# A change to a kernel

A Trainium2 kernel in Tile. Each change is traced through the code before it is run; then its result is given, and at the end why.

## The inputs

From the reference program:

~~~python
D_MODEL = 1024
BATCH = 1
SEQ = 512
DEPTH = 2
GRID_W = 64
CTX_LEN = 256
QBLOCK = 128
ROPE_THETA = 10000.0
NORM_EPS = 1e-6
NEG_INF = -1e30
DIFF_HEADS = 4
DIFF_QK_DIM = 32
DIFF_V_DIM = 64
SWA_Q_HEADS = 4
SWA_KV_HEADS = 2
SWA_HEAD_DIM = 64
WINDOW = 128
MLA_HEADS = 4
MLA_Q_RANK = 192
MLA_KV_RANK = 128
MLA_NOPE_DIM = 64
MLA_ROPE_DIM = 32
MLA_V_DIM = 64
GQA_Q_HEADS = 4
GQA_KV_HEADS = 2
GQA_HEAD_DIM = 64
FFN_DIM = 2816
CONV_WIDTH = 3
N_MOD = 6
DIFF_COLS = 4 * DIFF_HEADS * DIFF_QK_DIM + DIFF_HEADS * DIFF_V_DIM
SWA_COLS = (SWA_Q_HEADS + 2 * SWA_KV_HEADS) * SWA_HEAD_DIM
MLA_COLS = MLA_Q_RANK + MLA_KV_RANK + MLA_ROPE_DIM
GQA_COLS = (GQA_Q_HEADS + 2 * GQA_KV_HEADS) * GQA_HEAD_DIM
IN_COLS = DIFF_COLS + SWA_COLS + MLA_COLS + GQA_COLS
MIX_WIDTH = (DIFF_HEADS * DIFF_V_DIM + SWA_Q_HEADS * SWA_HEAD_DIM
             + MLA_HEADS * MLA_V_DIM + GQA_Q_HEADS * GQA_HEAD_DIM)
kernel_name = "hybrid_head_group_diffusion_trunk"
def setup_inputs(seed: int = 0) -> dict:
    key = jax.random.key(seed)
    keys = iter(jax.random.split(key, 32))
    L, D = DEPTH, D_MODEL
    def normal(shape, scale):
        return jax.random.normal(next(keys), shape, jnp.float32) * scale
    def gain(shape):
        return 1.0 + normal(shape, 0.05)
    return {
        "x": normal((BATCH, SEQ, D), 1.0),
        "c": normal((BATCH, D), 1.0),
        "ctx": normal((BATCH, CTX_LEN, D), 1.0),
        "c_ctx": normal((D,), 1.0),
        "w_mod": normal((L, D, N_MOD * D), 0.5 * D ** -0.5),
        "b_mod": normal((L, N_MOD * D), 0.01),
        "g_mix_pre": gain((L, D)),
        "g_mix_post": gain((L, D)),
        "g_ffn_pre": gain((L, D)),
        "g_ffn_post": gain((L, D)),
        "w_in": normal((L, D, IN_COLS), D ** -0.5),
        "diff_lam_q1": normal((L, DIFF_QK_DIM), 0.1),
        "diff_lam_k1": normal((L, DIFF_QK_DIM), 0.1),
        "diff_lam_q2": normal((L, DIFF_QK_DIM), 0.1),
        "diff_lam_k2": normal((L, DIFF_QK_DIM), 0.1),
        "diff_g_sub": gain((L, DIFF_V_DIM)),
        "swa_sink": normal((L, SWA_Q_HEADS), 1.0),
        "mla_g_q": gain((L, MLA_Q_RANK)),
        "mla_g_kv": gain((L, MLA_KV_RANK)),
        "mla_w_uq": normal((L, MLA_Q_RANK, MLA_HEADS * (MLA_NOPE_DIM + MLA_ROPE_DIM)), MLA_Q_RANK ** -0.5),
        "mla_w_ukv": normal((L, MLA_KV_RANK, MLA_HEADS * (MLA_NOPE_DIM + MLA_V_DIM)), MLA_KV_RANK ** -0.5),
        "gqa_g_q": gain((L, GQA_HEAD_DIM)),
        "gqa_g_k": gain((L, GQA_HEAD_DIM)),
        "w_out": normal((L, MIX_WIDTH, D), MIX_WIDTH ** -0.5),
        "ffn_w_up": normal((L, D, 2 * FFN_DIM), D ** -0.5),
        "ffn_conv_w": normal((L, CONV_WIDTH, 2 * FFN_DIM), CONV_WIDTH ** -0.5),
        "ffn_conv_b": normal((L, 2 * FFN_DIM), 0.01),
        "ffn_w_down": normal((L, FFN_DIM, D), FFN_DIM ** -0.5),
    }
def setup_inputs(seed=0):
    import zlib
    import numpy as np
    out = dict(_drawn_inputs(seed))
    spreads = {}
    factors = {'g_mix_pre': 2.896,
     'g_ffn_post': 2.824,
     'diff_lam_k1': 3.392,
     'diff_lam_q2': 6.309,
     'diff_lam_k2': 8.0,
     'diff_g_sub': 13.042,
     'swa_sink': 64.0,
     'mla_g_q': 8.0,
     'mla_g_kv': 6.954,
     'gqa_g_q': 8.0,
     'gqa_g_k': 8.0,
     'ffn_conv_b': 8.0}
    for name, (base, spread) in spreads.items():
        noise = np.random.default_rng([zlib.crc32(name.encode()), seed]).standard_normal(out[name].shape)
        drawn = base * np.exp(spread * noise) if base else spread * noise
        out[name] = jnp.asarray(drawn.astype(out[name].dtype))
    for name, factor in factors.items():
        out[name] = (out[name] * factor).astype(out[name].dtype)
    return out
~~~

## The kernel

This version passes the check below. Parts that the changes do not touch are left out, as marked.

~~~python
import math
from contextlib import ExitStack
import numpy as np
import concourse.bacc as bacc
import concourse.bass as bass
import concourse.tile as tile
from concourse import mybir
from concourse.bass_utils import run_bass_kernel_spmd
F32 = mybir.dt.float32
F32R = mybir.dt.float32r
AF = mybir.ActivationFunctionType
ALU = mybir.AluOpType
AX = mybir.AxisListType
PSUM = bass.MemoryType.PSUM
DRAM = bass.MemoryType.DRAM
P = 128
D = 1024
KD = D // P
S = 512
C = 256
T = S + C
GAP = 2
L = 2
FFN = 2816
NF = FFN // P
# ... lines 26 to 39 left out
def _in_cols():
# ... lines 41 to 57 left out
    vs = list(range(o1 + 384, o1 + 512)) + list(range(o3 + 384, o3 + 512))
# ... lines 59 to 73 left out
PC_LAYER = {}
# ... lines 75 to 80 left out
def _tables():
    pos = np.arange(S)
# ... lines 83 to 108 left out
def host_arrays(inp):
    f = {k: np.asarray(v) for k, v in inp.items()}
# ... lines 111 to 113 left out
    a["cv"] = np.broadcast_to(np.stack([f["c"][0], f["c_ctx"]])[None], (P, 2, D))
    tiles, (vd, vs) = _in_cols()
    wi = f["w_in"]
    a["win"] = np.stack([_ktiles(_take(wi, t)) for t in tiles], 1)
    a["winv"] = np.stack([_ktiles(_take(wi, t)) for t in (vd, vs)], 1)
    a["xn"] = np.concatenate([f["x"][0], f["ctx"][0]], 0).reshape(T // P, P, D)
    a["ct"] = np.stack([f["c"][0], f["c_ctx"]], 1).reshape(KD, P, 2).transpose(1, 0, 2)
    wm = f["w_mod"][0][:, :2 * D].reshape(KD, P, 2, 4, 256).transpose(3, 1, 0, 2, 4)
    a["wm0"] = wm[:, :, :, ::-1].reshape(4, P, KD, 512)
    wk = f["w_mod"][0].reshape(D, 6, D)[:, [2, 4, 3]].reshape(KD, P, 6, 512)
    a["wmk"] = wk.transpose(2, 1, 0, 3)
    a["wmod"] = f["w_mod"].reshape(L, D, 6, KD, P).transpose(0, 2, 3, 4, 1)
# ... lines 126 to 133 left out
    a["wout"] = f["w_out"].reshape(L, KD, P, D)
    a["wup"] = _ktiles(f["ffn_w_up"].reshape(L, D, 2 * NF, P).transpose(0, 2, 1, 3))
    a["wdn"] = f["ffn_w_down"].reshape(L, NF, P, D)
# ... lines 137 to 142 left out
    for l in range(L):
# ... lines 144 to 150 left out
        put("cb", l, _col(f["ffn_conv_b"][l]))
        put("gsub", l, f["diff_g_sub"][l][r % 64])
        put("gq", l, f["gqa_g_q"][l][d64])
        put("gk", l, f["gqa_g_k"][l][d64])
        mq = np.ones((P, 2), np.float32)
        mq[:, 0] = f["mla_g_q"][l][:128]
        mq[:64, 1] = f["mla_g_q"][l][128:]
        put("mq", l, mq)
        put("mkv", l, f["mla_g_kv"][l])
        put("sink", l, np.broadcast_to(f["swa_sink"][l][None], (P, 4)))
    a["pc"] = pc
    lam = np.stack([f["diff_lam_q1"], f["diff_lam_k1"], f["diff_lam_q2"], f["diff_lam_k2"]], 1)
    a["lam"] = np.broadcast_to(lam[None], (P,) + lam.shape)
    a["rope"], a["mask"], a["sel"] = _tables()
    a["ident"] = np.eye(P, dtype=np.float32)
    return {k: np.ascontiguousarray(v) for k, v in a.items()}
def _rot_cols_mla():
    out = []
    for half in range(2):
        for h in range(4):
            for ax in range(2):
                for i in range(8):
                    out.append(h * 96 + ax * 16 + half * 8 + i)
    return out
I32 = mybir.dt.int32
PB, PP = (5, 5), (3, 3)
ORDER = ("DQ0 DK0 Vd DQ1 late SK d0 ahead mask DK1 + SQ0 d1 GK Vs + d2 s0 + d3 GQ1 SQ1 + GQ0 s1 + s2 lam g0 + "
# ... lines 178 to 183 stand in the diff
        self.c = [pool.tile([P, KD, C + GAP], F32R, tag="hc", name="hc") for _ in range(2)]
    def seg(self, part, k, o, n):
        return self.x[part][:, k, o:o + n] if o < S else self.c[part][:, k, GAP + o - S:GAP + o - S + n]
    def gapped(self, part, k):
        return self.c[part][:, k]
class Prog:
    def __init__(self, tc, I, out, dump=None):
        self.tc, self.nc, self.I, self.out = tc, tc.nc, I, out
        self.dump = dump or {}
        self.ps = {}
    def pcc(self, l, name, j=0, n=1):
        o, _ = PC_LAYER[name]
        return self.pc[l][:, o + j:o + j + n]
    def split(self, src, hi, lo, eng):
        self.nc.scalar.activation(out=hi, in_=src, func=AF.Copy)
        n = src.shape[-1]
        step = 256 if eng is self.nc.gpsimd and len(src.shape) == 2 else n
        for o in range(0, n, step):
            c = slice(o, min(n, o + step)) if step < n else slice(None)
            a, b, d = (src[:, c], hi[:, c], lo[:, c]) if step < n else (src, hi, lo)
            eng.tensor_tensor(out=d, in0=a, in1=b.bitcast(F32), op=ALU.subtract)
    def weights(self, src, cols, pool=None, tags=("wh", "wl"), bufs=2, eng=None, raw="wr"):
        nc = self.nc
        raw = (self.wp if raw == "wr" else pool).tile([P, 1024], F32, tag=raw, bufs=3 if raw == "wr" else 2, name="wr")
        self.gate = nc.sync.dma_start(out=raw[:, :cols], in_=src)
        hi = (pool or self.wp).tile([P, 1024], F32R, tag=tags[0], bufs=bufs, name="wh")
        lo = (pool or self.wp).tile([P, 1024], F32R, tag=tags[1], bufs=bufs, name="wl")
        self.split(raw[:, :cols], hi[:, :cols], lo[:, :cols], eng or nc.gpsimd)
        return hi, lo
    def mm3(self, ps, lh, ll, rh, rl, first, last):
        mm = self.nc.tensor.matmul
        mm(ps, lh, rh, start=first, stop=False)
        mm(ps, lh, rl, start=False, stop=False)
        mm(ps, ll, rh, start=False, stop=last)
    def bank(self, tag):
        return self.ps[tag][0].tile([P, 512], F32, tag=tag, bufs=self.ps[tag][1], name=tag)
    def psum(self, st, name, **tags):
        p = st.enter_context(self.tc.tile_pool(name=name, bufs=1, space=PSUM, reuse_waits="tile"))
        self.ps.update({k: (p, v) for k, v in tags.items()})
    def wide(self, name, tag="A"):
        p, n = self.ps[tag]
        return p.tile([P, 1024], F32, tag=tag, bufs=n, name=name)
    def rsqrt(self, ss, n, inv):
        nc = self.nc
        v, y, w = (self.sp.tile([P, 12], F32, tag=t, bufs=2, name=t)[:, :n] for t in ("rs_v", "rs_y", "rs_w"))
        nc.vector.tensor_scalar(out=v, in0=ss, scalar1=inv, scalar2=EPS, op0=ALU.mult, op1=ALU.add)
        nc.vector.tensor_scalar(out=y.bitcast(I32), in0=v.bitcast(I32), scalar1=-0.5, scalar2=float(0x5F3759DF),
                                op0=ALU.mult, op1=ALU.add)
        nc.vector.tensor_scalar(out=v, in0=v, scalar1=-0.5, scalar2=None, op0=ALU.mult)
        for _ in range(3):
            if n == 1:
                nc.vector.scalar_tensor_tensor(out=w, in0=y, scalar=y, in1=v, op0=ALU.mult, op1=ALU.mult)
            else:
                nc.vector.tensor_tensor(out=w, in0=y, in1=y, op=ALU.mult)
                nc.vector.tensor_tensor(out=w, in0=w, in1=v, op=ALU.mult)
            nc.vector.scalar_tensor_tensor(out=y, in0=w, scalar=1.5, in1=y, op0=ALU.add, op1=ALU.mult)
        return y
    def bcast(self, cols, nt, tag):
        ps = self.bank(tag)
# ... lines 243 to 245 left out
    def run(self):
        tc, nc, I = self.tc, self.nc, self.I
        with ExitStack() as st:
            cp = st.enter_context(tc.tile_pool(name="const", bufs=1))
# ... lines 250 to 253 left out
            self.wp = st.enter_context(tc.tile_pool(name="wp", bufs=2))
            self.hp = st.enter_context(tc.tile_pool(name="hp", bufs=2))
            self.sp = st.enter_context(tc.tile_pool(name="small", bufs=2))
            self.dp = st.enter_context(tc.tile_pool(name="dram", bufs=1, space=DRAM))
            self.xs = self.dp.tile([T // P, P, D], F32, name="xs")
            self.ys = [self.dp.tile([KD, P, T], F32, name=f"ys{l}") for l in range(L)]
# ... lines 260 to 262 left out
    def layer(self, l, h):
        self.l, self.nb = l, PB[l]
        tc = self.tc
        tiles = [0, 1, 2, 3] if l == L - 1 else [4, 5, 0, 1, 2, 3]
        with ExitStack() as st:
            with tc.tile_pool(name=f"mixa{l}", bufs=1, reuse_waits="tile") as ma:
                with ExitStack() as s2:
                    self.psum(s2, f"psM{l}", A=2, pj=1, po=1, tp=2)
                    self.mq = s2.enter_context(tc.tile_pool(name=f"mixp{l}", bufs=1, reuse_waits="tile"))
                    if l == 0:
                        with tc.tile_pool(name="pre", bufs=1, reuse_waits="tile") as fp:
                            h = self.start(ma, fp)
                    self.mix(l, h, P * len(tiles), ma)
                self.psum(st, f"psD{l}", dn=2)
                with ExitStack() as s2:
                    self.psum(s2, f"psT{l}", tr=4)
                    h, up = self.wout(l, tiles, ma, s2.enter_context(tc.tile_pool(name=f"wo{l}", bufs=1, reuse_waits="tile")))
            with tc.tile_pool(name=f"ffn{l}", bufs=1, reuse_waits="tile") as fp:
                return self.ffn_main(l, tiles, fp, h, up)
    def start(self, ma, fp):
        nc, I, cp = self.nc, self.I, self.cp
# ... lines 284 to 312 left out
        def norm(o, n):
# ... lines 314 to 322 left out
            rs = self.rsqrt(ss[:, :n // P], n // P, 1.0 / D)
# ... lines 324 to 335 left out
        for c in range(4):
# ... lines 337 to 353 left out
            for k in (2 * c, 2 * c + 1):
                shift(k, 0, S)
            if c < 2:
                with self.tc.issue_after(self.gate.ins):
                    ws.append(self.weights(I["win"][0, (DQ0, DK0)[c]].rearrange("p k c -> p (k c)"), KD * P))
            if c == 1:
                norm(S, C)
        for k in range(KD):
            shift(k, S, C)
        self.early = ws
        return h
    def late(self):
        nc, I, cp = self.nc, self.I, self.cp
# ... lines 367 to 369 left out
        nc.sync.dma_start(out=self.sel, in_=I["sel"])
        self.lamv = cp.tile([P, L, 4, 32], F32, name="lamv")
        nc.sync.dma_start(out=self.lamv, in_=I["lam"])
        for l in range(1, L):
            nc.sync.dma_start(out=self.pc[l], in_=I["pc"][l])
        self.lam, self.gsub = [], []
        self.lams(0)
    def dump_hl(self, name, h, n):
        o = self.dump[name]
        for k in range(KD):
            for x in range(2):
                for a, b in ((0, S), (S, C)):
                    self.nc.gpsimd.dma_start(out=o[x * D + k * P:x * D + (k + 1) * P, a:a + b], in_=h.seg(x, k, a, b).bitcast(F32))
    def lams(self, l):
# ... lines 384 to 386 left out
        nc.vector.tensor_tensor(out=pr, in0=self.lamv[:, l, 0:4:2, :], in1=self.lamv[:, l, 1:4:2, :], op=ALU.mult)
        s = self.sp.tile([P, 2], F32, tag="ls", bufs=1, name="ls")
        nc.vector.tensor_reduce(out=s, in_=pr, axis=AX.X, op=ALU.add)
        nc.scalar.activation(out=s, in_=s, func=AF.Exp)
        lam = cp.tile([P, 1], F32, name=f"lam{l}")
        nc.vector.tensor_tensor(out=lam, in0=s[:, 0:1], in1=s[:, 1:2], op=ALU.subtract)
        nc.vector.tensor_scalar(out=lam, in0=lam, scalar1=li, scalar2=None, op0=ALU.add)
        self.lam.append(lam)
        g = cp.tile([P, 1], F32, name=f"gs{l}")
        nc.vector.tensor_scalar(out=g, in0=self.pcc(l, "gsub"), scalar1=1.0 - li, scalar2=None, op0=ALU.mult)
        self.gsub.append(g)
    def cond(self, fp):
        cb = [fp.tile([P, D], F32, name=f"cb{v}") for v in range(2)]
        for v in range(2):
            self.nc.sync.dma_start(out=cb[v], in_=self.I["cv"][:, v])
            self.nc.scalar.activation(out=cb[v], in_=cb[v], func=AF.Silu)
        return cb
    def mod_steps(self, fp, blocks, cb, bufs):
        nc = self.nc
        queue, todo = [], list(blocks)
        def load():
            if todo:
                raw = fp.tile([P, D], F32, tag="wm", bufs=bufs, name="wm")
                l, ch, f, _ = key = todo.pop(0)
                nc.sync.dma_start(out=raw, in_=self.I["wmod"][l, ch, f])
                queue.append((key, raw))
        def go():
            if not queue:
                return
            (l, ch, f, vs), raw = queue.pop(0)
            for v in vs:
                j = raw if v == vs[-1] else fp.tile([P, D], mybir.dt.bfloat16, tag="junk", bufs=1, name="junk")
                nc.vector.scalar_tensor_tensor(out=j, in0=raw, scalar=1.0, in1=cb[v], op0=ALU.mult, op1=ALU.mult,
                                               accum_out=self.mods[l][:, ch, f, v:v + 1])
            load()
            if f == KD - 1:
                m = self.mods[l][:, ch, :, 0:len(vs)]
                nc.vector.tensor_tensor(out=m, in0=m, in1=self.pcc(l, "bm", ch * KD, KD).unsqueeze(2).to_broadcast([P, KD, len(vs)]), op=ALU.add)
        for _ in range(bufs - 1):
            load()
        return go
    def mod_load(self, i, x):
        w = self.mq.tile([P, 4, 512], F32, tag="wk", bufs=2, name="wk")
        self.nc.sync.dma_start(out=w, in_=self.I["wmk"][i, :, 4 * x:4 * x + 4])
        return w
    def mod_rows(self, ps, w, x):
        for j in range(4):
            self.nc.tensor.matmul(ps[32 * j:32 * j + 32], self.ctz[:, 4 * x + j], w[:, j], start=x == 0, stop=x == 1, tile_position=(0, 32 * j))
    def mod_cols(self, ps, pool, tag):
        nc = self.nc
        row = pool.tile([P, 512], F32, tag="row", bufs=1, name="row")
        nc.scalar.activation(out=row, in_=ps, func=AF.Copy)
        mt = self.bank(tag)
        for j in range(4):
            nc.tensor.matmul(mt[:, 2 * j:2 * j + 2], row[:, j * P:(j + 1) * P], self.fold[:, 0:2], start=True, stop=True)
        return mt
    def mod_chunk(self, i, ws):
        ps = self.bank("tp")
        for x in range(2):
            self.mod_rows(ps, ws[x], x)
        mt = self.mod_cols(ps, self.mq, "tp")
        ch, f = (2, 4, 3)[i // 2], i % 2 * 4
# ... lines 449 to 455 stand in the diff
    def gates(self, l, kind, t, cg, pool, bufs):
        nc = self.nc
        v = t >= 4
        if v not in cg:
            c = self.sp.tile([P, KD], F32, tag="gate", bufs=2, name="gate")
            nc.vector.tensor_tensor(out=c, in0=self.mods[l][:, 2 if kind == "mix" else 5, :, int(v)],
                                    in1=self.pcc(l, "gmo" if kind == "mix" else "gfo", 0, KD), op=ALU.mult)
            dg = pool.tile([P, D], F32, tag="dgs", bufs=1, name="dgs").rearrange("p (k f) -> p k f", k=KD)
            nc.gpsimd.tensor_tensor(out=dg, in0=self.ident.unsqueeze(1).to_broadcast([P, KD, P]),
                                    in1=c.unsqueeze(2).to_broadcast([P, KD, P]), op=ALU.mult)
            cg[v] = pool.tile([P, D], F32, tag="cg", bufs=bufs, name="cg")
            for i in range(2):
                ps = self.bank("tr")
                nc.tensor.matmul(ps, self.onesp, dg[:, 4 * i:4 * i + 4].rearrange("p k f -> p (k f)"), start=True, stop=True)
                nc.scalar.activation(out=cg[v][:, i * 512:(i + 1) * 512], in_=ps, func=AF.Copy)
        return cg[v]
    def coefs(self, l, kind, tiles):
        c0, out = (0 if kind == "mix" else 3), {}
        for v in ((1, 0) if tiles[0] >= 4 else (0,)):
            sc = self.sp.tile([P, KD], F32, tag="coef", bufs=2, name="coef")
            self.nc.vector.scalar_tensor_tensor(out=sc, in0=self.mods[l][:, c0 + 1, :, v], scalar=1.0,
                                                in1=self.pcc(l, "gmp" if kind == "mix" else "gfp", 0, KD), op0=ALU.add, op1=ALU.mult)
            out[v] = (sc, self.mods[l][:, c0, :, v])
        return out
    def post_norm(self, y, cg, xsrc, dst, pool, eng):
        nc = self.nc
# ... lines 482 to 493 stand in the diff
        sc, sh = coef
        o = t * P if t < 4 else GAP + (t - 4) * P
        hi, lo = (a[:, :, o:o + P] for a in (h.x if t < 4 else h.c))
        for i in (0, 4):
            ps = self.bank("tr")
            m = pool.tile([P, 4, P], F32, tag="m", bufs=2, name="m")
            for k in range(4):
                nc.tensor.transpose(ps[:, k * P:(k + 1) * P], x[:, (i + k) * P:(i + k + 1) * P], self.ident)
            for k in range(4):
                src, a, b = ps[:, k * P:(k + 1) * P], sc[:, i + k:i + k + 1], sh[:, i + k:i + k + 1]
                if i:
                    nc.vector.tensor_scalar(out=m[:, k], in0=src, scalar1=a, scalar2=b, op0=ALU.mult, op1=ALU.add)
                else:
                    nc.scalar.activation(out=m[:, k], in_=src, func=AF.Identity, bias=b, scale=a)
            self.split(m, hi[:, i:i + 4], lo[:, i:i + 4], nc.vector if i else nc.gpsimd)
    def proj(self, l, m, h, n, mp, early=False, scale=1.0, sq=None):
        nc = self.nc
        hi, lo = self.early.pop(0) if early and self.early else self.weights(self.I["win"][l, m].rearrange("p k c -> p (k c)"), KD * P)
        wide = self.wide("pw") if early else None
        p = self.mq.tile([P, T], F32, tag="p", bufs=PP[self.l], name="p")
        for o, w in (((S, C), (0, S)) if l else ((0, S), (S, C))):
            if o >= n:
                continue
            ps = (self.bank("tp") if o else wide[:, :w]) if early else self.bank("pj")
            for k in range(KD):
                self.mm3(ps[:, :w], hi[:, k * P:(k + 1) * P], lo[:, k * P:(k + 1) * P],
                         h.seg(0, k, o, w), h.seg(1, k, o, w), k == 0, k == KD - 1)
            nc.scalar.activation(out=p[:, o:o + w], in_=ps[:, :w], func=AF.Copy if isinstance(scale, float) else AF.Identity, scale=scale)
# ... lines 522 to 524 left out
    def rope(self, p, tab, mp, rows=None):
        nc = self.nc
        ct, st = (self.ropet[:, 0], self.ropet[:, 1]) if tab == 64 else (self.ropet[:, 2], self.ropet[:, 3])
        u = self.mq.tile([P, T], F32, tag="u", bufs=1, name="u")[:, :S]
        if rows is None:
            nc.vector.tensor_tensor(out=u[0:64], in0=p[64:128, :S], in1=st[64:128], op=ALU.mult)
            nc.vector.tensor_tensor(out=u[64:128], in0=p[0:64, :S], in1=st[0:64], op=ALU.mult)
            a, b = 0, 128
        else:
            nc.vector.tensor_tensor(out=u[64:96], in0=p[96:128, :S], in1=st[96:128], op=ALU.mult)
            nc.vector.scalar_tensor_tensor(out=u[96:128], in0=p[64:96, :S], scalar=-1.0, in1=st[64:96], op0=ALU.mult, op1=ALU.mult)
            a, b = 64, 128
        nc.gpsimd.tensor_tensor(out=p[a:b, :S], in0=p[a:b, :S], in1=ct[a:b], op=ALU.mult)
        nc.vector.tensor_tensor(out=p[a:b, :S], in0=p[a:b, :S], in1=u[a:b], op=ALU.add)
    def hilo(self, p, n, mp, a=0, b=P):
        f = self.mq.tile([P, 2, T], F32R, tag="f", bufs=2, name="f")
        self.split(p[a:b, :n], f[a:b, 0, :n], f[a:b, 1, :n], self.nc.gpsimd)
        return f
    def scratch(self):
        return self.dp.tile([2, P, T], F32, tag="sc", bufs=16, name="sc")
    def op(self, mp):
        return mp.tile([P, 2, T], F32R, tag="op", bufs=4, name="op")
    def headnorm(self, p, n, g, selcol, mp, pattern, tag, ut):
        nc = self.nc
        nt = n // P
        sq = self.mb.tile([P, T], F32, tag=ut, bufs=self.nb, name="sq")
# ... lines 551 to 554 left out
        rs = self.rsqrt(ss[:, :2 * nt], 2 * nt, 1.0 / 64)
        self.spread(p, n, rs, g, pattern, mp, tag, ut)
    def spread(self, p, n, rs, g, pattern, mp, tag, ut):
        nc = self.nc
        nt = n // P
        le = (self.mq if ut == "u" else self.mb).tile([P, T], F32, tag=ut, bufs=1 if ut == "u" else self.nb, name="le")
        if pattern == 32:
            nc.gpsimd.tensor_copy(le[:, :n].rearrange("p (t x h j) -> p t x h j", x=2, h=2, j=32),
                                  rs.rearrange("p (t h) -> p t h", h=2).unsqueeze(2).unsqueeze(4).to_broadcast([P, nt, 2, 2, 32]))
        else:
            nc.gpsimd.tensor_copy(le[:, :n].rearrange("p (t j) -> p t j", j=64), rs.unsqueeze(2).to_broadcast([P, 2 * nt, 64]))
        for o, w in ((0, S), (S, C)):
            if o < n:
                rb = self.bcast(lambda t: le[:, o + t * P:o + (t + 1) * P], w // P, tag)
                nc.vector.scalar_tensor_tensor(out=p[:, o:o + w], in0=p[:, o:o + w], scalar=g, in1=rb[:, :w], op0=ALU.mult, op1=ALU.mult)
    def fullnorm(self, p, n, rs, g):
        for o, w in ((0, S), (S, C)):
            if o < n:
                rb = self.bcast(lambda t: rs[:, o // P + t:o // P + t + 1].to_broadcast([P, P]), w // P, "pj")
                self.nc.vector.scalar_tensor_tensor(out=p[:, o:o + w], in0=p[:, o:o + w], scalar=g, in1=rb[:, :w], op0=ALU.mult, op1=ALU.mult)
    def vweights(self, l, j):
        return [self.weights(self.I["winv"][l, j][:, 4 * i:4 * i + 4].rearrange("p k c -> p (k c)"), 1024,
                             eng=None if l or j else self.nc.vector) for i in range(2)]
    def vpair(self, ps, t0, ws, h):
        mm = self.nc.tensor.matmul
        for t in (t0, t0 + 1):
# ... lines 581 to 598 left out
    def vsplit(self, vt, t, ps):
        src = ps.rearrange("p (t d) -> p t d", d=64)
# ... lines 601 to 616 left out
    def rot(self, l, m, h, n, mp):
# ... lines 618 to 626 left out
        elif m == GK:
            p = self.proj(l, m, h, n, mp, sq=sq)
            rs = self.sums([(sq, P)], n, self.sel[:, 0:2], 64)
# ... lines 630 to 662 left out
        self.gate = self.nc.sync.dma_start(out=o[64:96, :, :n].bitcast(F32), in_=rs[:, a:a + 32, :n].rearrange("h r n -> r h n"))
        return o
    def softmax(self, mp, passes, qcol, keys, fac, sink=None, mask=None):
# ... lines 666 to 683 left out
        ps = full[:, base:base + nk]
        st = self.sp.tile([P, 4], F32, tag="st", bufs=8, name="st")
        mx, nm, rs, es = (st[:, i:i + 1] for i in range(4))
        if fac is None:
# ... lines 688 to 690 left out
            scale = 1.0
        else:
            scale, ns = fac
            nc.vector.tensor_reduce(out=mx, in_=ps[:, :nk], axis=AX.X, op=ALU.max)
            nc.vector.tensor_tensor(out=nm, in0=mx, in1=ns, op=ALU.mult)
        pt = self.mb.tile([P, T], F32, tag="P", bufs=self.nb, name="P")
# ... lines 697 to 732 left out
    def values(self, c, kts, pos, ptile, vt, vh, yrow, y):
# ... lines 734 to 737 left out
        for i in range(0, len(kts), 2):
            pair = kts[i:i + 2]
# ... lines 740 to 752 left out
        tmp = self.mb.tile([P, 256], F32, tag="to", bufs=1, name="to")[yrow:yrow + 64]
        dst = y[yrow:yrow + 64, c * 256:(c + 1) * 256]
# ... lines 755 to 763 left out
    def mix(self, l, h, TQ, mp):
        tc, nc, I = self.tc, self.nc, self.I
        with ExitStack() as st:
            self.mb = st.enter_context(tc.tile_pool(name=f"mixb{l}", bufs=1, reuse_waits="tile"))
# ... lines 768 to 773 left out
    def streams(self, l, h, TQ, mp, nsink):
# ... lines 775 to 789 left out
        ops = {}
        held = []
        def diff(hd):
# ... lines 793 to 797 left out
            def fin(yt=y["d"]):
# ... lines 799 to 817 left out
            return self.mb.tile([P, T], F32, tag="P", bufs=self.nb, name="yr")
# ... lines 819 to 841 left out
        def mask():
            raw = self.mq.tile([P, T], F32, tag="p", bufs=PP[self.l], name="mraw")
# ... lines 844 to 868 left out
        for _ in range(4):
# ... lines 870 to 879 left out
    def mla(self, l, h, TQ, mp, res):
        nc, I = self.nc, self.I
# ... lines 882 to 889 left out
        tmp = [self.hp.tile([P, KD * S], F32R, tag="hx", name="mt") for _ in range(2)]
# ... lines 891 to 911 left out
        for pr in range(2):
            m = slice(pr * P, (pr + 1) * P)
            res["k"].append(self.parts(lambda ps, o, w: self.mm3(ps[:, :w], wkh[:, m], wkl[:, m], kvh[:, o:o + w], kvl[:, o:o + w], True, True), T, mp))
        yield
        wqh, wql = self.weights(I["wuq"][l].rearrange("p k c -> p (k c)"), 768)
        def up(ps, o, w, m):
            for k in range(2):
                c = slice(k * 384 + m * P, k * 384 + (m + 1) * P)
                r = P if k == 0 else 64
                self.mm3(ps[:, :w], wqh[:r, c], wql[:r, c], cq[k][0][:r, o:o + w], cq[k][1][:r, o:o + w], k == 0, k == 1)
        qr = self.mq.tile([P, T], F32, tag="p", bufs=PP[self.l], name="qr")
        for o, w in ((0, S), (S, C)):
            if o < TQ:
                ps = self.bank("pj")
                up(ps, o, w, 2)
                nc.scalar.activation(out=qr[:, o:o + w], in_=ps[:, :w], func=AF.Copy)
        self.rope(qr, 32, mp)
        res["qr"] = self.rot_scratch(self.hilo(qr, TQ, mp), TQ, 0, 64, 64)
        res["q"] = [self.parts(lambda ps, o, w: up(ps, o, w, pr), TQ, mp) for pr in range(2)]
        yield
    def parts(self, make, n, mp):
        nc = self.nc
        f = self.mq.tile([P, 2, T], F32R, tag="f", bufs=2, name="f")
        for o, w in ((0, S), (S, C)):
            if o < n:
                ps = self.bank("pj")
                make(ps, o, w)
                self.split(ps[:, :w], f[:, 0, o:o + w], f[:, 1, o:o + w], nc.vector)
# ... lines 940 to 942 left out
    def token_mm(self, ps, ah, al, bh, bl, first, last):
        mm = self.nc.tensor.matmul
        for i, (a, b) in enumerate(((ah, bh), (ah, bl), (al, bh))):
            for c in (slice(0, 512), slice(512, 1024)):
                mm(ps[:, c], a, b[:, c], start=first and i == 0, stop=last and i == 2)
    order = (0, 1, 2, 3, 6, 7, 4, 5)
    def out_operands(self, l, mp, TQ, tag, stage):
# ... lines 950 to 952 left out
        for i in range(0, t.shape[1] // T, 2):
            k = self.order[len(self.yh)]
            self.yh[k] = hi, lo = [t[:, (i + x) * T:(i + x + 1) * T] for x in range(2)]
            raw = stage()
            self.nc.sync.dma_start(out=raw[:, :TQ], in_=self.ys[l][k][:, :TQ])
            self.split(raw[:, :TQ], hi[:, :TQ], lo[:, :TQ], self.nc.vector)
    def wout(self, l, tiles, ma, wop):
        nc, I = self.nc, self.I
        TQ = P * len(tiles)
        ws = dict(zip(self.order, self.wo))
        for j, k in enumerate(self.order[2:]):
            ws[k] = self.weights(I["wout"][l, k], D, wop, ("woh", "wol"), 6, nc.vector if j % 2 else None, "wr" if j < 2 else "xr")
        self.out_operands(l, ma, TQ, "v", lambda: wop.tile([P, D], F32, tag="x1", bufs=2, name="yr"))
        yh = self.yh
        h = Hidden(self.hp)
        if tiles[0] >= 4:
            for a in h.c:
                nc.gpsimd.memset(a[:, :, 0:GAP].bitcast(F32), 0.0)
        cg = {}
        coef = self.coefs(l, "ffn", tiles)
        pend = []
        pss = {}
        for i, t in enumerate(tiles):
            c = slice(t * P, (t + 1) * P)
            ts = tiles[:2] if i == 0 else tiles[i:i + 1] if i > 1 else ()
            for a in ts:
                pss[a] = self.wide("wo", "dn")
            for k, a in [(k, a) for k in self.order[:5] for a in ts] + [(k, a) for a in ts for k in self.order[5:]]:
                b = slice(a * P, (a + 1) * P)
                self.token_mm(pss[a], yh[k][0][:, b], yh[k][1][:, b], *ws[k], k == self.order[0], k == self.order[-1])
            ps = pss[t]
            x = wop.tile([P, D], F32, tag="x1", bufs=2, name="x1")
            g = self.gates(l, "mix", t, cg, wop, 1)
            rest = [f() for f in pend]
            self.post_norm(ps, g, (self.xs if l else I["xn"])[t], x, wop, nc.vector)
            nc.sync.dma_start(out=self.xs[t], in_=x)
            if f"xm{l}" in self.dump:
                nc.gpsimd.dma_start(out=self.dump[f"xm{l}"][c], in_=x)
            if t == tiles[-1]:
                s1, s2 = ((0, 2 * P), (2 * P, P)) if l == L - 1 else ((S, C), (0, 3 * P))
                up = [(m, self.wide("ue", "dn"), self.weights(I["wup"][l, m].rearrange("p k c -> p (k c)"), KD * P)) for m in (0, NF)]
                self.up_part(*up[0], h, s1)
            for f in rest:
                f()
            pend = [lambda x=x, t=t: self.pre_norm(x, t, coef[t >= 4], h, wop)]
        self.up_part(*up[0], h, s2)
        self.up_part(*up[1], h, s1)
        pend[0]()()
        self.up_part(*up[1], h, s2)
        return h, up
    def up_part(self, m, ps, w, h, *segs):
        hi, lo = w
        for o, n in segs:
# ... lines 1006 to 1026 stand in the diff
                        _, ps, w = early[0]
                        self.up_part(*early.pop(0), h, (3 * P, P))
                    else:
# ... lines 1030 to 1090 stand in the diff
        if not last:
            self.earlyv = self.vweights(l + 1, 0), {}
            raw = self.wp.tile([P, 1024], F32, tag="wr", bufs=3, name="vr")
            for i, t in enumerate((4, 0)):
                ps = self.wide("ve", "dn")[:, :512]
                self.vpair(ps, t, self.earlyv[0], hn)
                r = self.earlyv[1][t] = raw[:, i * 512:(i + 1) * 512]
                nc.scalar.activation(out=r, in_=ps, func=AF.Copy)
                if i == 0:
                    pend[0]()()
        su.close()
        return None if last else hn
def kernel(**inputs):
    arrays = host_arrays(inputs)
    nc = bacc.Bacc("TRN2", target_bir_lowering=False, num_devices=1, dynamic_dma_scratch_size=1024)
    I = {k: nc.dram_tensor(k, a.shape, mybir.dt.from_np(a.dtype), kind="ExternalInput").ap() for k, a in arrays.items()}
    out = nc.dram_tensor("out", [S // P, P, D], F32, kind="ExternalOutput").ap()
    with tile.TileContext(nc, schedule_with_timeline_sim=True) as tc:
        Prog(tc, I, out).run()
    r = run_bass_kernel_spmd(nc, [arrays], core_ids=[0])
    o = np.asarray(r.results[0]["out"])
    return o.reshape(1, S, D)
~~~

## The check

Each version is built for the chip and then run in the instruction-level simulator with its race detector on. The run must end, and the outputs must be finite and agree with the reference within bounds. A version can fail by a data race, a semaphore race, a deadlock, NaN or inf, wrong values, a read of memory that it has not written, or a refusal by the build. The simulator fills memory that was never written with NaN and refuses most reads of bytes that still belong to an earlier tile. Tile gives a tile its slot at its first write; tiles of one tag take their slots in the order in which the code first writes them, while other ready work may be reordered; a deadlock over slots is found when the kernel is built.

## Change 1, to the kernel above

~~~diff
--- before.py
+++ after.py
@@ -178,6 +178,8 @@
          "mla g1 s3 g2 g3 mla mla l0 l1 l2 out l3",
          "DQ0 Vd DK0 DK1 GQ0 mask Vs DQ1 SQ1 d0 SK d1 d2 GK GQ1 SQ0 d3 s0 s1 s2 mla mla g0 g1 g2 s3 mla out g3 "
          "l0 l1 l2 l3")
+def like(a, b):
+    return a.rearrange("p (a d) -> p a d", a=2) if len(b.shape) == 3 else a
 class Hidden:
     def __init__(self, pool):
         self.x = [pool.tile([P, KD, S], F32R, tag="hx", name="hx") for _ in range(2)]
@@ -449,7 +451,7 @@
         self.nc.vector.tensor_tensor(out=self.mods[0][:, ch, f:f + 4], in0=mt[:, :8].rearrange("p (f v) -> p f v", v=2),
                                      in1=self.pcc(0, "bm", ch * KD + f, 4).unsqueeze(2).to_broadcast([P, 4, 2]), op=ALU.add)
     def rms(self, src, pool):
-        junk = pool.tile([P, D], mybir.dt.bfloat16, tag="sj", bufs=1, name="sj")
+        junk = like(pool.tile([P, D], mybir.dt.bfloat16, tag="sj", bufs=1, name="sj"), src)
         ss = self.sp.tile([P, 1], F32, tag="ss", bufs=4, name="ss")
         self.nc.scalar.activation(out=junk, in_=src, func=AF.Square, accum_out=ss)
         return self.rsqrt(ss, 1, 1.0 / D)
@@ -482,12 +484,12 @@
         x = pool.tile([P, D], F32, tag="xr", bufs=2, name="xr")
         nc.sync.dma_start(out=x, in_=xsrc)
         rs = self.rms(y, pool)
-        nc.vector.scalar_tensor_tensor(out=dst, in0=y, scalar=rs, in1=cg, op0=ALU.mult, op1=ALU.mult)
-        eng.tensor_tensor(out=dst, in0=dst, in1=x, op=ALU.add)
+        nc.vector.scalar_tensor_tensor(out=dst, in0=y, scalar=rs, in1=like(cg, y), op0=ALU.mult, op1=ALU.mult)
+        eng.tensor_tensor(out=dst, in0=dst, in1=like(x, dst), op=ALU.add)
     def pre_norm(self, x, t, coef, h, pool):
         rs = self.rms(x, pool)
         xn = pool.tile([P, D], F32, tag="dgs", bufs=1, name="xn")
-        self.nc.scalar.activation(out=xn, in_=x, func=AF.Copy, scale=rs)
+        self.nc.scalar.activation(out=like(xn, x), in_=x, func=AF.Copy, scale=rs)
         return lambda: self.by_feature(xn, t, coef, h, pool)
     def by_feature(self, x, t, coef, h, pool):
         nc = self.nc
@@ -1006,21 +1008,83 @@
             for k in range(KD):
                 hh, hl = (h.gapped(x, k) if o == S else h.seg(x, k, o, n) for x in range(2))
                 self.mm3(ps[:, o:o + hh.shape[1]], hi[:, k * P:(k + 1) * P], lo[:, k * P:(k + 1) * P], hh, hl, k == 0, k == KD - 1)
+    PLACE = dict(zip((1, 3, 4, 7, 2, 5, 6), range(7)))
+    def operand(self, j, pair, tmp, fp, ntp):
+        nc = self.nc
+        (g1, g2), (w1, w2) = pair
+        a11, a21, a12, a22 = (g.rearrange("p (t h c) -> p t h c", h=2, c=P)[:, :, x] for g in (g1, g2) for x in range(2))
+        b11, b12, b21, b22 = (w[:, 512 * x:512 * x + 512] for w in (w1, w2) for x in range(2))
+        if j in (5, 7):
+            tmp["s"] = fp.tile([P, ntp, P], F32, tag="S", bufs=2, name="S")
+            tmp["t"] = fp.tile([P, 512], F32, tag="T", bufs=2, name="T")
+        s, t = tmp.get("s"), tmp.get("t")
+        def s_(x, y, op):
+            nc.vector.tensor_tensor(out=s, in0=x, in1=y, op=op)
+        def t_(x, y):
+            nc.gpsimd.tensor_tensor(out=t, in0=x, in1=y, op=ALU.subtract)
+        if j == 5:
+            s_(a21, a22, ALU.add)
+            t_(b12, b11)
+        elif j == 6:
+            s_(s, a11, ALU.subtract)
+            t_(b22, t)
+        elif j == 3:
+            s_(a12, s, ALU.subtract)
+        elif j == 4:
+            t_(t, b21)
+        elif j == 7:
+            s_(a11, a21, ALU.subtract)
+            t_(b22, b12)
+        x = {1: a11, 2: a12, 4: a22}.get(j, s)
+        w = {1: b11, 2: b21, 3: b22}.get(j, t)
+        ah, al = (fp.tile([P, ntp, P], F32R, tag=n, bufs=4, name=n) for n in ("ah", "al"))
+        bh, bl = (fp.tile([P, 512], F32R, tag=n, bufs=4, name=n) for n in ("bh", "bl"))
+        self.split(x, ah, al, nc.vector)
+        self.split(w, bh, bl, nc.gpsimd)
+        return ah, al, bh, bl
+    def product(self, j, pairs, tmps, fp, ntp, acc, first):
+        nc = self.nc
+        ops = [self.operand(j, p, t, fp, ntp) for p, t in zip(pairs, tmps)]
+        for t0 in range(0, ntp, 2):
+            n = min(2, ntp - t0)
+            ps = self.wide("dn", "dn")
+            for x in range(n):
+                t = t0 + x
+                for i, (ah, al, bh, bl) in enumerate(ops):
+                    self.mm3(ps[:, 512 * x:512 * x + 512], ah[:, t], al[:, t], bh, bl, i == 0, i == len(ops) - 1)
+            y = acc[:, self.PLACE[j], 512 * t0:512 * (t0 + n)]
+            if first:
+                nc.scalar.activation(out=y, in_=ps[:, :512 * n], func=AF.Copy)
+            else:
+                nc.vector.tensor_tensor(out=y, in0=y, in1=ps[:, :512 * n], op=ALU.add)
+    def inner(self, l, i, fp):
+        raw = fp.tile([P, 1024], F32, tag="dr", bufs=4, name="dr")
+        self.gate = self.nc.sync.dma_start(out=raw, in_=self.I["wdn"][l, i])
+        return raw
+    def combine(self, acc):
+        v = {j: acc[:, p] for j, p in self.PLACE.items()}
+        for out, x, y, op in ((6, 6, 1, ALU.add), (1, 1, 2, ALU.add), (7, 7, 6, ALU.add), (3, 3, 6, ALU.add), (3, 3, 5, ALU.add),
+                              (4, 7, 4, ALU.subtract), (7, 7, 5, ALU.add)):
+            self.nc.vector.tensor_tensor(out=v[out], in0=v[x], in1=v[y], op=op)
     def ffn_main(self, l, tiles, fp, h, early):
         nc, I = self.nc, self.I
         last = l == L - 1
         W = S if last else T + GAP
-        acc = {t: fp.tile([P, D], F32, tag="x", bufs=6, name="acc") for t in tiles}
-        sizes = [3, 3, 4, 4, 4, 4]
+        N = S if last else T
+        ntp = N // 256
+        acc = fp.tile([P, 7, ntp * 512], F32, name="acc")
+        sizes = [4, 4, 4, 4, 4, 2]
         i = 0
         todo = None
         pend = []
+        work = []
         su = ExitStack()
         self.psum(su, f"psA{l}", A=2)
         up = su.enter_context(self.tc.tile_pool(name=f"up{l}", bufs=1, reuse_waits="tile"))
         for gi, sz in enumerate(sizes):
             gt, dw = [], []
-            for i in range(i, i + sz):
+            fin = gi == len(sizes) - 1
+            for n, i in enumerate(range(i, i + sz)):
                 uv = []
                 for m in (i, NF + i):
                     if early:
@@ -1030,61 +1094,71 @@
                         ps = self.wide("up")
                         w = self.weights(I["wup"][l, m].rearrange("p k c -> p (k c)"), KD * P)
                         self.up_part(m, ps, w, h, *(((0, S),) if last else ((S, C), (0, S))))
-                    u = up.tile([P, T + GAP], F32, tag="ut", bufs=4, name="ut")
+                    u = up.tile([P, T + GAP], F32, tag="ut", bufs=4 if last else 3, name="ut")
                     nc.scalar.activation(out=u[:, :W], in_=ps[:, :W], func=AF.Identity, bias=self.pcc(l, "cb", m), scale=self.pcc(l, "w1", m))
                     nc.vector.scalar_tensor_tensor(out=u[:, 1:W], in0=ps[:, 0:W - 1], scalar=self.pcc(l, "w0", m), in1=u[:, 1:W],
                                                    op0=ALU.mult, op1=ALU.add)
                     nc.vector.scalar_tensor_tensor(out=u[:, 0:W - 1], in0=ps[:, 1:W], scalar=self.pcc(l, "w2", m), in1=u[:, 0:W - 1],
                                                    op0=ALU.mult, op1=ALU.add)
                     uv.append(u)
+                    for _ in range((4, 3)[len(uv) - 1] if fin else (2, 1)[len(uv) - 1]):
+                        if work:
+                            work.pop(0)()
                 a, v = uv
                 nc.scalar.activation(out=a[:, :W], in_=a[:, :W], func=AF.Silu)
-                nc.vector.tensor_tensor(out=a[:, :W], in0=a[:, :W], in1=v[:, :W], op=ALU.mult)
-                gh = fp.tile([P, T + GAP], F32R, tag="gh", bufs=5, name="gh")
-                gl = fp.tile([P, T + GAP], F32R, tag="gl", bufs=5, name="gl")
-                self.split(a[:, :W], gh[:, :W], gl[:, :W], nc.gpsimd)
-                gt.append((gh, gl))
-                dw.append(self.weights(I["wdn"][l, i], 1024, fp, ("dh", "dl"), 4))
+                g = fp.tile([P, N], F32, tag="gr", bufs=6, name="gr")
+                nc.vector.tensor_tensor(out=g[:, :S], in0=a[:, :S], in1=v[:, :S], op=ALU.mult)
+                if not last:
+                    nc.vector.tensor_tensor(out=g[:, S:], in0=a[:, S + GAP:W], in1=v[:, S + GAP:W], op=ALU.mult)
+                if fin:
+                    raw = self.inner(l, i, fp)
+                    gh, gl = (fp.tile([P, N], F32R, tag="gr", bufs=6, name="gp") for _ in range(2))
+                    self.split(g, gh, gl, nc.gpsimd)
+                    dh, dl = (fp.tile([P, 1024], F32R, tag="dr", bufs=4, name="dp") for _ in range(2))
+                    self.split(raw, dh, dl, nc.gpsimd)
+                    gt.append((gh, gl))
+                    dw.append((dh, dl))
+                else:
+                    gt.append(g)
+                    while not work and len(dw) < len(gt):
+                        dw.append(self.inner(l, i - n + len(dw), fp))
                 if l == 0:
                     with self.tc.issue_after(self.gate.ins):
                         if todo is None:
                             cb = self.cond(up)
                             order = [(0, 5, (0, 1)), (1, 1, (0, 1)), (1, 0, (0, 1))] + [(1, ch, (0,)) for ch in (2, 3, 4, 5)]
-                            todo = self.mod_steps(up, [(y, ch, f, vs) for y, ch, vs in order for f in range(KD)], cb, 6)
+                            todo = self.mod_steps(up, [(y, ch, f, vs) for y, ch, vs in order for f in range(KD)], cb, 2)
                         for _ in range(3):
                             todo()
             i += 1
-            fin = gi == len(sizes) - 1
-            if fin:
-                su.close()
-                self.psum(su, f"psU{l}", tr=4)
-                up = su.enter_context(self.tc.tile_pool(name=f"fin{l}", bufs=1, reuse_waits="tile"))
-                cg = {}
-                for t in tiles:
-                    self.gates(l, "ffn", t, cg, up, 2)
-                if not last:
-                    hn = Hidden(self.hp)
-                    coef = self.coefs(l + 1, "mix", tiles)
+            if not fin:
+                pairs = [((gt[x], gt[x + 1]), (dw[x], dw[x + 1])) for x in range(0, sz, 2)]
+                tmps = [{} for _ in pairs]
+                work = [lambda j=j, p=pairs, t=tmps, f=gi == 0: self.product(j, p, t, fp, ntp, acc, f) for j in (1, 2, 5, 6, 3, 4, 7)]
+                continue
+            self.combine(acc)
+            su.close()
+            self.psum(su, f"psU{l}", tr=4)
+            up = su.enter_context(self.tc.tile_pool(name=f"fin{l}", bufs=1, reuse_waits="tile"))
+            cg = {}
+            for t in tiles:
+                self.gates(l, "ffn", t, cg, up, 2)
+            if not last:
+                hn = Hidden(self.hp)
+                coef = self.coefs(l + 1, "mix", tiles)
             for t in tiles:
                 ps = self.wide("dn", "dn")
-                o = t * P + (GAP if t >= 4 else 0)
+                o = t * P
                 for k in range(sz):
                     self.token_mm(ps, gt[k][0][:, o:o + P], gt[k][1][:, o:o + P], *dw[k], k == 0, k == sz - 1)
-                y = acc[t]
-                if gi == 0:
-                    nc.scalar.activation(out=y, in_=ps, func=AF.Copy)
-                else:
-                    nc.vector.tensor_tensor(out=y, in0=y, in1=ps, op=ALU.add)
-                if not fin:
-                    continue
+                y = acc[:, t % 2 * 2:t % 2 * 2 + 2, t // 2 * 512:t // 2 * 512 + 512]
+                nc.vector.tensor_tensor(out=y, in0=y, in1=like(ps, y), op=ALU.add)
                 self.post_norm(y, cg[t >= 4], self.xs[t], y, up, nc.vector if t == tiles[-1] else nc.gpsimd)
-                if f"xf{l}" in self.dump:
-                    nc.gpsimd.dma_start(out=self.dump[f"xf{l}"][t * P:(t + 1) * P], in_=y)
                 if last:
-                    nc.sync.dma_start(out=self.out[t], in_=y)
+                    nc.sync.dma_start(out=like(self.out[t], y), in_=y)
                     continue
                 if t < 4:
-                    nc.sync.dma_start(out=self.xs[t], in_=y)
+                    nc.sync.dma_start(out=like(self.xs[t], y), in_=y)
                 for f in pend:
                     f()()
                 pend = [lambda y=y, t=t: self.pre_norm(y, t, coef[t >= 4], hn, up)]
~~~

### Trace

1. Hunks in order.
- `like(a, b)`: views a `[P, 1024]` AP as `[P, 2, 512]` when `b` is 3-D.
- `rms`, `post_norm`, `pre_norm`: tags `sj`, `cg`, `xr`, `dgs` are seen through `like`.
- `PLACE`, `operand`: new tags `S` and `T` (2 bufs), `ah/al/bh/bl` (4 bufs each).
- `product`: PSUM tag `dn`, adds into `acc`.
- `inner`: tag `dr`, 4 bufs, `[P, 1024]`.
- `combine`: seven VectorE ops on `acc`.
- `ffn_main`: one `acc` of `[P, 7, ntp*512]`, sizes `[4,4,4,4,4,2]`, `ut` 3 bufs in layer 0, `gr` 6 bufs, `wm` 2 bufs. The last pair of inner blocks goes through `token_mm`, with operands in tags `gr` and `dr`.
- Tail: `y` is a 3-D slice of `acc`; the stores use `like`.

2. Is the algebra right? `a11, a21, a12, a22` come out as g1 h=0, g1 h=1, g2 h=0, g2 h=1, so the row halves are even and odd token tiles.
- Products: S1=a21+a22, T1=b12-b11 for j=5. S2=S1-a11, T2=b22-T1 for j=6. j=3 is (a12-S2)·b22. j=4 is a22·(T2-b21). j=7 is (a11-a21)·(b22-b12).
- `combine`: v6=P1+P6, v1=P1+P2, v7=P7+v6, v3=P3+v6+P5, v4=v7-P4, v7=v7+P5. These are C11, C12, C21 and C22 of the Winograd form. The order matters: v4 takes v7 before P5 is added, and the tuple has it so.

3. Does the tail slice meet the right places? `PLACE` gives 1→0, 3→1, 4→2, 7→3. Token tile 5 takes `acc[:, 2:4, 1024:1536]`, which is C21 and C22 at t//2=2. Token tile 0 takes `acc[:, 0:2, 0:512]`. Both are right.

4. PSUM: `ps[:, 512*x:512*x+512]` is one whole bank for each group, so a `start` clears only its own bank. With `dn` 2×2 banks and `A` 2×2 banks, the sum is 8. For ntp=3 the trips are t0=0, n=2 and t0=2, n=1, and `y` covers 1024 and then 512 columns. No GpSimd op in the new code reads PSUM: `t_` reads `w` and `t`, and both are SBUF.

5. Is all deferred work run, and is `acc` written before it is added to? For gi=0, `work` carries `f=True`. In gi=1 three items run per inner block: (1,2,5), (6,3,4), (7). All seven places are therefore written by ScalarE Copy before gi=2 adds. In the last group `(4, 3)` runs all seven in its first block, i=20. `combine` thus follows every product.

6. `gr` slots, 6. Group 0 fills 4. In group 1, g4 and g5 take the other two. At the third block P7 has been issued before `g` is made, so g6 may wait for group 0's release. In the last group the tiles are g20, gh20, gl20, g21, gh21, gl21: six tiles for six slots, and group 4's four are released by the products issued before g20. This closes.

7. `dr` slots in the ordinary groups, 4. Group 0 loads one per block. In group 1 the `while not work` line holds loading until P7 is issued. At n=2 it loads `i - n + 0, 1, 2`, at n=3 the last. Four live, four slots.

8. `dr` slots in the last group. Does `bufs=4` suffice there? At i=20 group 4's four raw tiles have their last readers issued, so all four slots come free. First writes in order:
- raw20 by DMA takes slot A.
- dh20 by `nc.scalar.activation` takes B; dl20 by the GpSimd subtract takes C.
- raw21 by DMA takes D.
- dh21: raw20's last reader is the dl20 subtract, so A comes free, and dh21 takes A.
- dl21: the slots hold dh21 (A), dh20 (B), dl20 (C), raw21 (D).

The instruction that first writes dl21 is `eng.tensor_tensor(out=d, in0=a, in1=b.bitcast(F32), op=ALU.subtract)`, whose `in0` is raw21 columns 0:256 and whose `in1` is dh21. So raw21 and dh21 cannot be released before it. Five tiles must be live over four slots.

9. Can B or C be released earlier? dh20 and dl20 are `dw[0]`. They are read by `self.token_mm(ps, ..., *dw[k], k == 0, k == sz - 1)` for every `t in tiles`, six times in layer 0 and four in layer 1. Each `t` also runs k=1, which reads dl21, and its `dn` tile is freed only after the add that follows k=1. With two `dn` slots at most two tiles could start k=0 ahead; the third waits for a slot. The last reader of dl20 therefore depends on dl21, and dl21 on dl20's slot. The ring is closed: dl21's write → slot of dh20 or dl20 → last `token_mm` → dl21. No reordering opens it, and splitting into 256-column pieces does not help, since the first piece already needs both slots.

10. Do other tags relieve it? `dp` is created with `tag="dr", bufs=4` in the same pool `fp` as `inner`, so it shares those four slots. The old code had its own `dh` and `dl` tags with raw data in `wr`, which kept these apart.

11. Operand tags: at most 2 pairs each make one of `ah, al, bh, bl`, so two live per product out of four. `S` and `T` are made at j=5 and j=7, one for each pair: the second round waits for the last readers of the first (j=3, j=4), which are issued earlier. No ring.

12. `mod_steps` with `bufs=2`: one tile is prefetched, `load()` in `go` takes the second. 22·3=66 calls cover 56 blocks. `junk` is only for the two-vector case, as before.

13. Space, layer 0. `fp`: acc 43008, gr 18432, dr 16384, S 3072, T 4096, ah/al 12288, bh/bl 16384, together 113664 bytes. `up`: 9240+8192+8192+2048 = 27672. The old two pools were 88144 and 47136, so the growth is 6056 bytes per partition. With `wp` at 28672 and `hp` (hx and hc) at 49280 the visible sum is 219288. The const pool's lines are left out, so the total cannot be formed; a refusal for space stays possible but unshown.

14. `like(self.out[t], y)` views a DRAM `[P, 1024]` as `[P, 2, 512]`, matching `y`. `accum_out` in `rms` stays one value over both free dims. These close.

15. Weighing: algebra, placement and PSUM use hold. The `dr` shortage in the last group is certain on every schedule, and already in layer 0. The space sum is only a possibility. The forecast is a deadlock over slots, found when the kernel is built, at the first write of the second `dl`.

Verdict before the run: it deadlocks (chance of passing: 6 in 100).

### Result

The version deadlocked.

~~~text
DeadlockException: Deadlock detected!
Tile coef_15395 (needed by I-15396, InstTensorScalarPtr from kernel.py::478) is waiting for a slot of tag 'coef' (without tag= or offset=, a tile's tag is its name) of pool 'small' (bufs=2); all of that tag's slots are held by coef_10889, coef_10891.
Tile dp_10842 (needed by I-10844, InstTensorTensor from kernel.py::206) is waiting for a slot of tag 'dr' of pool 'ffn0' (bufs=4); all of that tag's slots are held by dp_10698, dp_10699, dp_10841, dr_10833.
Tile dn_11000 (needed by I-11001, InstMatmult from kernel.py::949) is waiting for a slot of tag 'dn' (without tag= or offset=, a tile's tag is its name) of pool 'psD0' (bufs=2); all of that tag's slots are held by dn_10893, dn_10926.
Tile xr_11014 (needed by I-11015, InstDMACopy from kernel.py::485) is waiting for a slot of tag 'xr' (without tag= or offset=, a tile's tag is its name) of pool 'fin0' (bufs=2); all of that tag's slots are held by xr_10907, xr_10940.
If the tiles on a line above must be live at the same time, raise bufs= for their tag or give some of them another tag.
  line 1182, in kernel: with tile.TileContext(nc, schedule_with_timeline_sim=True) as tc:
~~~

## Trying a fix

Steps 8 to 10 found this fault. In the message `dp_10842` is dl21; the four `dr` slots of pool `ffn0` are held by `dp_10698`, `dp_10699` (dh20, dl20), `dp_10841` (dh21) and `dr_10833` (raw21). The last group's raw loads must leave tag `dr`.

~~~diff
--- before.py
+++ after.py
@@ -1112,5 +1112,6 @@
                     nc.vector.tensor_tensor(out=g[:, S:], in0=a[:, S + GAP:W], in1=v[:, S + GAP:W], op=ALU.mult)
                 if fin:
-                    raw = self.inner(l, i, fp)
+                    raw = self.wp.tile([P, 1024], F32, tag="wr", bufs=3, name="dr")
+                    self.gate = nc.sync.dma_start(out=raw, in_=I["wdn"][l, i])
                     gh, gl = (fp.tile([P, N], F32R, tag="gr", bufs=6, name="gp") for _ in range(2))
                     self.split(g, gh, gl, nc.gpsimd)
~~~

Tag `dr` then carries only dh20, dl20, dh21 and dl21 in the last group: four tiles for four slots, all freed by group 4's products. A raw tile in `wr` is released by its own split, so its waits reach only earlier work. No byte is added, whereas a fifth `dr` buffer would cost 4096. The open risk is step 13's growth of 6056 bytes beside a left-out const pool, which the deadlock may have hidden; numerical bounds come next. Chance of passing: 62 in 100.

The patched version passed the check.

The run confirms the cause and that four `dr` slots suffice for the last group's split halves; it also settles the space doubt for this version, which was not run on a chip. The patch cures the fault for the check and keeps the whole algorithm of the change. It gives up separate slots: the last group's raw loads now share three `wr` slots with the `wup` loads. Taking the raw loads out of tag `dr` is one way and not a necessity: the five live tiles need only not all share its four slots.

## Why change 1 failed

The rule comes from the message: a tile waits while every slot of its tag is held. A build fails when the release of each holder depends on the waiting tile itself, as in the ring of step 9. Before the change `dh` and `dl` had their own tags with four slots each, and raw data went to `wr`, so a raw tile never took a slot from a split result.

On a chip. The build stops while the instructions are being ordered, so no program exists and nothing reaches a chip.

The trace in hindsight. The forecast was right. Steps 8 and 9 decided it: "Five tiles must be live over four slots", closed into a ring through the `token_mm` reads. The `xr` and `coef` lines of the message, which the trace did not foresee, are likely knock-on waits, since both are gone once `dr` is mended. The sums of step 13 recount: 113664, 27672, a growth of 6056, and 219288 bytes for the four pools named, before padding and without the `small` pool. That step rested on left-out const lines; the patched version keeps the same pools, tag sizes and buffer counts and builds, so its space doubt is settled. The combination order and the `gr`, `S` and `T` rotation also stand unchanged in the patched version, which passes the check.

To carry over. When tiles of different kinds share one tag, such as a raw tile and its split results, count the tiles live at each first write, including that write's own inputs and any earlier tiles whose last reader also needs the new one.
